# A change to a kernel

A Trainium2 kernel in raw Bass. Each change is traced through the code before it is run; then its result is given, and at the end why.

## The inputs

From the reference program:

~~~python
D_MODEL = 1024
BATCH = 1
SEQ = 512
DEPTH = 2
HEAD_DIM = 64
A_Q_HEADS = 8
A_KV_HEADS = 2
A_RADIUS = 128
B_HEADS = 4
B_V_DIM = 2 * HEAD_DIM
C_PATTERNS = ((128, 1), (512, 4), (2048, 16))
C_HEADS = 8
D_HEADS = 8
D_Q_RANK = 384
D_KV_RANK = 256
D_NOPE = 64
D_ROPE = 32
D_V = 64
ROPE_THETA = 10000.0
N_BRANCH = 4
BRANCH_WIDTH = 512
D_FF = 2816
CONV_WIDTH = 3
Q_BLOCK = 128
EPS = 1e-6
NEG = -1e30
IN_SPLITS = (
    A_Q_HEADS * HEAD_DIM,
    A_KV_HEADS * HEAD_DIM,
    A_KV_HEADS * HEAD_DIM,
    2 * B_HEADS * HEAD_DIM,
    2 * B_HEADS * HEAD_DIM,
    B_HEADS * B_V_DIM,
    3 * len(C_PATTERNS) * C_HEADS * HEAD_DIM,
    D_Q_RANK,
    D_KV_RANK,
    D_ROPE,
    N_BRANCH * D_MODEL,
)
N_IN = sum(IN_SPLITS)
kernel_name = "hybrid_gated_parallel_attn_encoder"
_drawn_inputs = setup_inputs
def setup_inputs(seed: int = 0) -> dict:
    key = jax.random.key(seed)
    ks = iter(jax.random.split(key, 40))
    f32 = jnp.float32
    L = DEPTH
    def nrm(shape, scale):
        return jax.random.normal(next(ks), shape, f32) * scale
    def gain(shape):
        return 1.0 + nrm(shape, 0.05)
    x = jax.random.normal(next(ks), (BATCH, SEQ, D_MODEL), f32)
    positions = (jnp.arange(SEQ, dtype=jnp.int32)[None, :]
                 + jax.random.randint(next(ks), (BATCH, 1), 0, 4096, dtype=jnp.int32))
    return {
        "x": x,
        "positions": positions,
        "norm1_g": gain((L, D_MODEL)),
        "w_in": nrm((L, D_MODEL, N_IN), D_MODEL ** -0.5),
        "a_q_norm": gain((L, HEAD_DIM)),
        "a_k_norm": gain((L, HEAD_DIM)),
        "a_sink": nrm((L, A_Q_HEADS), 0.5),
        "b_q_norm": gain((L, HEAD_DIM)),
        "b_k_norm": gain((L, HEAD_DIM)),
        "b_lam_q1": nrm((L, B_HEADS, HEAD_DIM), 0.1),
        "b_lam_k1": nrm((L, B_HEADS, HEAD_DIM), 0.1),
        "b_lam_q2": nrm((L, B_HEADS, HEAD_DIM), 0.1),
        "b_lam_k2": nrm((L, B_HEADS, HEAD_DIM), 0.1),
        "b_subln_g": gain((L, B_V_DIM)),
        "c_q_norm": gain((L, HEAD_DIM)),
        "c_k_norm": gain((L, HEAD_DIM)),
        "d_cq_norm": gain((L, D_Q_RANK)),
        "d_ckv_norm": gain((L, D_KV_RANK)),
        "d_w_uq": nrm((L, D_Q_RANK, D_HEADS * (D_NOPE + D_ROPE)), D_Q_RANK ** -0.5),
        "d_w_ukv": nrm((L, D_KV_RANK, D_HEADS * (D_NOPE + D_V)), D_KV_RANK ** -0.5),
        "d_q_norm": gain((L, D_NOPE + D_ROPE)),
        "d_k_norm": gain((L, D_NOPE + D_ROPE)),
        "w_branch": nrm((L, N_BRANCH, BRANCH_WIDTH, D_MODEL), BRANCH_WIDTH ** -0.5),
        "w_o": nrm((L, D_MODEL, D_MODEL), D_MODEL ** -0.5),
        "norm2_g": gain((L, D_MODEL)),
        "ffn_w_up": nrm((L, D_MODEL, 2 * D_FF), D_MODEL ** -0.5),
        "ffn_conv_w": nrm((L, CONV_WIDTH, 2 * D_FF), CONV_WIDTH ** -0.5),
        "ffn_conv_b": nrm((L, 2 * D_FF), 0.01),
        "ffn_w_down": nrm((L, D_FF, D_MODEL), D_FF ** -0.5),
    }
def setup_inputs(seed=0):
    import zlib
    import numpy as np
    out = dict(_drawn_inputs(seed))
    spreads = {}
    factors = {'a_q_norm': 7.418,
     'a_k_norm': 6.591,
     'a_sink': 8.0,
     'c_q_norm': 6.926,
     'c_k_norm': 6.854,
     'd_cq_norm': 8.0,
     'd_ckv_norm': 8.0,
     'd_q_norm': 8.0,
     'd_k_norm': 8.0,
     'ffn_conv_b': 5.657}
    for name, (base, spread) in spreads.items():
        noise = np.random.default_rng([zlib.crc32(name.encode()), seed]).standard_normal(out[name].shape)
        drawn = base * np.exp(spread * noise) if base else spread * noise
        out[name] = jnp.asarray(drawn.astype(out[name].dtype))
    for name, factor in factors.items():
        out[name] = (out[name] * factor).astype(out[name].dtype)
    return out
~~~

## The kernel

This version passes the check below. Parts that the changes do not touch are left out, as marked.

~~~python
import math
from contextlib import ExitStack
import numpy as np
import concourse.bass as bass
from concourse import mybir
F32 = mybir.dt.float32
F32R = mybir.dt.float32r
I32 = mybir.dt.int32
ALU = mybir.AluOpType
ACT = mybir.ActivationFunctionType
AXX = mybir.AxisListType.X
P = 128
DM, SEQ, DEPTH = 1024, 512, 2
TT = SEQ // P
DC = DM // P
HD = 64
# ... lines 17 to 20 left out
RES = 4
QR, KVR, NOPE, ROPE, DV = 384, 256, 64, 32, 64
# ... lines 23 to 30 left out
ROW = dict(norm1=0, norm2=8, cq=16, ckv=19, subln=21, aq=22, ak=23, bq=24, bk=25, cqn=26, ckn=27, dq=28, dk=29)
# ... lines 32 to 36 left out
C_SLOPES = [[2.0 ** (-8.0 * (j * 8 + i + 1) / 24) for i in range(8)] for j in range(3)]
def shape_constants():
# ... lines 39 to 48 left out
    for c in range(4):
        for half in range(2):
            rows = slice(64 * half, 64 * half + 64)
# ... lines 52 to 63 left out
class Signal:
    def __init__(self, handle, before, each, unit=1):
        self.handle, self.before, self.each, self.unit, self.n = handle, before, each, unit, 0
    def at(self, layer, k):
        return self.handle, self.unit * (layer * self.each + self.before + k)
    def up(self, own=None):
        self.n += 1
        if own is not None:
            own.last, own.k = self, self.n
        return self.handle, self.unit
class Own:
    def __init__(self, last, k=0):
        self.last, self.k = last, k
    def done(self, layer):
        return self.last.at(layer, self.k)
EACH = dict(
    raw_landed0=119, raw_landed1=119, hi_split=186, tile_split=186, tile_used=132, pj_ready=216, pj_act=108,
# ... lines 81 to 87 stand in the diff
    with ctx:
        _build(nc, io, ctx)
def _build(nc, io, ctx):
# ... lines 91 to 93 left out
    def signal(name, before=0, unit=1):
        s = Signal(ctx.enter_context(nc.semaphore(name)), before, EACH.get(name, 0), unit)
        signals[name] = s
        return s
# ... lines 98 to 106 left out
    rows = sb("rows", [P, 3, P])
# ... lines 108 to 115 left out
    stat = sb("stat", [P, 16, 32])
# ... lines 117 to 120 left out
    stage = work[:, 0:2048].rearrange("p (t n) -> p t n", t=4)
    sq = work[:, 2048:3072].rearrange("p (s n) -> p s n", s=2)
# ... lines 123 to 127 left out
    AD = 4096
# ... lines 129 to 138 left out
    merged = work[:, AD + 11776:AD + 15872].rearrange("p (c n) -> p c n", c=8)
# ... lines 140 to 144 left out
    gates = work[:, AD + 6144:AD + 8192].rearrange("p (t n) -> p t n", t=4)
# ... lines 146 to 156 left out
    raw_landed = [signal("raw_landed0", unit=16), signal("raw_landed1", unit=16)]
    hi_split = signal("hi_split")
    tile_split = signal("tile_split", before=2)
    tile_used = signal("tile_used", before=1)
    pj_ready = signal("pj_ready", before=1)
    pj_act = signal("pj_act")
    pj_dve = signal("pj_dve", before=8)
    sq_ready = signal("sq_ready")
    sq_used = signal("sq_used")
    normed = signal("normed")
    tp_ready = signal("tp_ready")
    tp_act = signal("tp_act", before=2)
    tp_dve = signal("tp_dve", before=2)
    s_ready = signal("s_ready")
    s_biased = signal("s_biased", before=1)
    p_ready = signal("p_ready")
    o_ready = signal("o_ready")
# ... lines 174 to 180 left out
    merged_sum = signal("merged_sum")
    merged_hi = signal("merged_hi")
    merged_lo = signal("merged_lo")
    conv_mid = signal("conv_mid")
    e_ready = signal("e_ready")
    hidden_val = signal("hidden_val")
    hidden_hi = signal("hidden_hi")
# ... lines 188 to 194 stand in the diff
    small_in = sem("small_in")
    setup_in = sem("setup_in")
# ... lines 197 to 202 left out
    rows_clear = sem("rows_clear")
# ... lines 204 to 249 left out
        for cb in range(2):
# ... lines 251 to 258 left out
    def all_keys(u):
        return 0, TT, TT // 2
    def near_keys(u):
# ... lines 262 to 265 left out
    def parameter_rows(layer):
        at = bass.ds(layer, 1)
        for name, key in (("norm1_g", "norm1"), ("norm2_g", "norm2"), ("d_cq_norm", "cq"), ("d_ckv_norm", "ckv"),
                          ("b_subln_g", "subln")):
            src = io[name][at].rearrange("a (r c) -> (a r) c", c=P)
# ... lines 271 to 278 stand in the diff
        yield rows[0:88, 1, :], conv_w[0:88, :]
        yield rows[0:44, 2, :], conv_w[88:132, :]
        yield rows[44:88, 2, :], io["ffn_conv_b"][at].rearrange("a (r c) -> (a r) c", c=P)
# ... lines 282 to 285 left out
    def _(sp):
        for dst, src in ((work[:, 512:1024].bitcast(I32), io["positions"][0, :].partition_broadcast(P)),
                         (work[:, 256:260].bitcast(I32), io["positions"].rearrange("a (t p) -> p (a t)", p=P)),
                         (work[:, 260:264].bitcast(I32), io["positions"].rearrange("a (p r) -> p (a r)", r=RES)),
# ... lines 290 to 295 stand in the diff
        with layers(sp) as l:
            for k, (pieces, chunks, cols, _last) in enumerate(weight_tiles(l)):
                sp.wait_ge(*tile_split.at(l, k - 1))
                dst = raw[:, k % 2, 0:chunks * cols].rearrange("p (c n) -> p c n", c=chunks)
                for at, n, src in pieces:
                    sp.dma_start(dst[:, :, at:at + n], src).then_inc(*(raw_landed[k % 2]).up())
        sp.wait_ge(*pj_dve.at(DEPTH, 0))
        sp.dma_start(io["y"].rearrange("a (t p) n -> p (a t) n", p=P), x_sb).then_inc(out_done, 16)
# ... lines 304 to 331 left out
    def _(pe):
        mm = nc.tensor.matmul
        pe.wait_ge(small_in, 16 * 4)
        with layers(pe) as l:
            n_tile, n_group, n_unit, n_normed = [0], [0], [0], [0]
# ... lines 337 to 391 left out
            def norm_transposes():
# ... lines 393 to 395 left out
                for c in range(DC):
# ... lines 397 to 405 left out
                    dst = norm_bank(g0, c)
# ... lines 407 to 433 left out
            def attention(n, scores_of, values_of, keys=all_keys, started=0, tile_out=None):
                if not started:
                    transposed_out()
                    pe.wait_ge(*pj_act.at(l, taken[pj_act]))
                first, group = n_unit[0], {}
                for step in range(started, n + 3):
                    if step < n:
                        if step >= 2:
                            pe.wait_ge(*s_biased.at(l, first + step - 1))
                        score(step, scores_of)
                    if 2 <= step < n + 2:
                        u = step - 2
                        pe.wait_ge(*p_ready.at(l, first + u + 1))
                        group[u] = n_group[0]
                        lo, hi, _mid = keys(u)
                        transposes([probs[:, u % 2, P * k:P * k + P] for k in range(lo, hi)], at=lo)
                    if step >= 3:
                        u = step - 3
                        pe.wait_ge(*tp_act.at(l, group[u] + 1))
                        pe.wait_ge(*tp_dve.at(l, group[u] + 1))
                        if u >= 2:
                            pe.wait_ge(*o_out.at(l, first + u - 1))
                        elif started and u == 0:
                            pe.wait_ge(*pj_act.at(l, taken[pj_act]))
                            pe.wait_ge(*pj_dve.at(l, taken[pj_dve]))
                        for out, st, mv, start, stop in values_of(u, OB[u % 2], probsT[:, u % 2, :]):
                            last = mm(out, st, mv, start=start, stop=stop)
                        last.then_inc(*o_ready.up())
                    if tile_out and step >= 12 and (step - 12) % 8 == 0:
                        tile_out((step - 12) // 8)
                n_unit[0] += n
                holder[2] = holder[3] = (o_out, n_unit[0])
# ... lines 466 to 527 left out
            attention(32, lambda u, out: [(out[:], qD[0:DQK, u % 8, P * (u // 8):P * (u // 8) + P], kD[0:DQK, u % 8, :])],
                      dense_values(lambda u, k: vD[:, k, DV * (u % 8):DV * (u % 8) + DV], DV),
                      tile_out=lambda t: normed_transposes(out_tiles(t)))
# ... lines 531 to 537 left out
            attention(32, a_scores,
                      dense_values(lambda u, k: vA[:, k, HD * ((u % 8) // 4):HD * ((u % 8) // 4) + HD], HD, near_keys),
                      keys=near_keys, started=2, tile_out=lambda t: normed_transposes(out_tiles(t)))
# ... lines 541 to 551 left out
            for cb in range(2):
                block(4, tokens_out(H), pj_dve,
                      before=lambda i, b: pe.wait_ge(*merged_lo.at(l, 2 * i + 2)) if cb == 0 and b == 0 else None)
            chunks_out = norm_transposes()
            hidden = 0
            for group in UP_GROUPS:
                for b in range(group):
                    block(4, features_out(H), pj_dve, before=chunks_out if hidden == 0 and b == 0 else None)
                for cb in range(2):
                    block(group, tokens_out(G), pj_dve,
                          before=lambda i, b: pe.wait_ge(*hidden_lo.at(l, hidden + 2 * i + 2)) if cb == 0 and b == 0 else None)
                hidden += 2 * group
    @block_.scalar
# ... lines 565 to 571 stand in the diff
            a(bias_b[:, t, :], work[:, 1024:1536], ACT.Abs, bias=stat[:, 0, t:t + 1]).then_inc(setup_act, 1)
        for r in range(RES):
            a(work[:, 2048 + P * r:2048 + P * r + P], work[:, 1024:1536].rearrange("p (i r) -> p r i", r=RES)[:, r, :], ACT.Abs,
# ... lines 575 to 578 left out
        a(trig[:, 1, :, :].rearrange("p t n -> p (t n)"), trig_abs, ACT.Sin).then_inc(setup_act, 1)
        act.wait_ge(x_in, 16)
        act.wait_ge(rows_clear, 1)
        act.wait_ge(setup_act, 11)
        with layers(act) as l:
            n_ready, n_group, n_unit, n_dve, n_merged = [0], [0], [0], [0], [0]
            own = Own(act_step)
            def ready():
                n_ready[0] += 1
                act.wait_ge(*pj_ready.at(l, n_ready[0]))
                return PJ[(n_ready[0] - 1) % 4]
            def group():
                n_group[0] += 1
                act.wait_ge(*tp_ready.at(l, n_group[0]))
                return TP[(n_group[0] - 1) % 2]
            L = bass.ds(l, 1)
            def direct(dst, src):
                act.dma_start(dst, src, allow_slow_non_contiguous=True).then_inc(*direct_in.up())
            keep = x_keep.rearrange("(t p) n -> p t n", p=P)
            def staged_squares(width, extra=None, view=lambda s: s, before=None):
                for t in range(4):
                    if before is not None:
# ... lines 601 to 623 stand in the diff
                act.wait_ge(*own.done(l))
                a(dst, src[:, :].rearrange("p (c n) -> p c n", c=4), ACT.Copy, **kw).then_inc(*tp_act.up(own))
            def squares(added):
                for half in range(2):
                    for t in range(4):
                        act.wait_ge(*pj_dve.at(l, added + 4 * half + t + 1))
# ... lines 630 to 648 left out
            def attention(n, started=0, tile_out=None, keys=all_keys, **kw):
                first = n_unit[0]
                for step in range(started, n + 3):
                    if 2 <= step < n + 2:
                        u = step - 2
                        lo, _hi, mid = keys(u)
                        src = group()
                        if u >= 2:
                            act.wait_ge(*o_ready.at(l, first + u - 1))
                        a(probsT[:, u % 2, P * lo:P * mid], src[:, P * lo:P * mid], ACT.Copy).then_inc(*tp_act.up(own))
                    if step < n:
                        exps(step, keys=keys, **kw)
                    if tile_out and step >= 12 and (step - 12) % 8 == 0:
                        tile_out((step - 12) // 8)
                n_unit[0] += n
            def gates_out():
# ... lines 665 to 668 left out
                for m in range(4):
                    src = ready()
                    act.wait_ge(*own.done(l))
                    a(gates[:, m, :], src[:, :], ACT.Tanh, scale=0.5).then_inc(*pj_act.up(own))
            def branch_skipped():
                n_ready[0] += 4
                n_dve[0] += 4
            def gates_and_branch(order, start=lambda: None):
                for cb in range(2):
# ... lines 678 to 683 stand in the diff
                return gTh[:, 0:4, P * t:P * t + P]
            squares(-8)
            src = group()
            act.wait_ge(*own.done(l))
            a(prm[:, 0:NROW], src[:, 0:NROW], ACT.Copy).then_inc(*act_step.up(own))
            act.wait_ge(*own.done(l))
            a(prm[:, NROW:NROW + 88], src[:, P:P + 88], ACT.Copy).then_inc(*tp_act.up(own))
            norm_out(ROW["norm1"])
            act.dma_start(keep, x_sb).then_inc(*x_moved.up())
            for n, name in enumerate(("d_q_norm", "d_k_norm")):
                direct(rope_rows[:, n, :], io[name][L, NOPE:DQK].broadcast_to([P, ROPE]))
            direct(sink[:], io["a_sink"][L, :].broadcast_to([P, 8]))
# ... lines 696 to 703 stand in the diff
                    act.wait_ge(*x_moved.at(l, 1))
                    act.wait_ge(*gains_in.at(l, 1))
                if j == 1:
                    act.wait_ge(*o_out.at(l, 32))
                    act.dma_start(c0_keep.rearrange("(t p) n -> p t n", p=P), oN).then_inc(*c0_moved.up())
                    for n in range(2):
                        act.dma_start(c0_stats[n].rearrange("(t p) h -> p t h", p=P),
                                      stat[:, 12 + n, :].rearrange("p (t h) -> p t h", t=4)).then_inc(*c0_moved.up())
# ... lines 712 to 718 left out
                if j == 1:
                    act.wait_ge(*c0_moved.at(l, 3))
                    act.dma_start(oC[:, 0, :, :], c0_keep.rearrange("(p r) n -> p r n", r=RES)).then_inc(*c0_moved.up())
                    for n in range(2):
                        act.dma_start(stat[:, 5 + 3 * n, :].rearrange("p (r h) -> p r h", r=RES),
                                      c0_stats[n].rearrange("(p r) h -> p r h", r=RES)).then_inc(*c0_moved.up())
                for t in range(4):
                    half_out(lambda c0, c1: kT[:, c0:c1, P * t:P * t + P], same=prm[:, ROW["ckn"]:ROW["ckn"] + 1])
# ... lines 727 to 733 stand in the diff
                attention(8 if j else 32, started=2, **kw)
            act.wait_ge(*c_diff.at(l, 1))
            act.wait_ge(*own.done(l))
            a(stat[:, 12:15, :], stat[:, 12:15, :], ACT.Exp).then_inc(*c_exp.up(own))
            staged_squares(512, extra=lambda t, src: (vA[:, t, :], src[:, P:2 * P]),
                           before=lambda r: hi_out(gTh[:, 0:4, :].rearrange("p c (i r) -> p r c i", r=RES)[:, r]))
# ... lines 740 to 760 left out
            for hb in range(2):
                staged_squares(512, extra=lambda t, src: (
                    vD[:, t, 256 * hb:256 * hb + 256].rearrange("p (h n) -> p h n", h=4),
                    src[:, :].rearrange("p (h n) -> p h n", h=4)[:, :, NOPE:P]),
                    view=lambda s: s.rearrange("p (h n) -> p h n", h=4)[:, :, 0:NOPE])
# ... lines 766 to 782 left out
            staged_squares(512)
            for t in range(4):
# ... lines 785 to 791 stand in the diff
            act.wait_ge(*o_ready.at(l, n_unit[0]))
            act.wait_ge(*x_moved.at(l, 1))
            act.dma_start(x_sb, keep).then_inc(*x_moved.up())
# ... lines 795 to 829 left out
    def _(dve):
# ... lines 831 to 861 left out
        su(v.tensor_tensor(bias_a, bias_a, bias_b, ALU.add))
        su(v.tensor_tensor(bias_c0, bias_c0, bias_b, ALU.add))
        dist = work[:, 2048:2560].rearrange("p (r n) -> p r n", r=4)
        for n in range(2):
            su(v.tensor_tensor(bias_c12[:, n, :].rearrange("p (r n) -> p r n", r=4), dist,
                               work[:, P * n:P * n + P].unsqueeze(1).to_broadcast([P, RES, P]), ALU.add))
        dve.wait_ge(x_in, 16)
        with layers(dve) as l:
            n_ready, n_group, n_unit, n_hi = [0], [0], [0], [0]
            own = Own(pj_dve)
            def ready():
                n_ready[0] += 1
                dve.wait_ge(*pj_ready.at(l, n_ready[0]))
                return PJ[(n_ready[0] - 1) % 4]
            def group():
                n_group[0] += 1
                dve.wait_ge(*tp_ready.at(l, n_group[0]))
                return TP[(n_group[0] - 1) % 2]
            def rsqrt(n, means):
# ... lines 881 to 888 left out
                for _i in range(3):
# ... lines 890 to 894 left out
                    v.scalar_tensor_tensor(y, t, 1.5, y, ALU.add, ALU.mult).then_inc(*dve_step.up(own))
            def sums(outs, before=None):
                for t in range(4):
                    if before is not None:
                        before(t)
# ... lines 900 to 906 stand in the diff
            def over(col, n):
                return col.unsqueeze(2).to_broadcast([P, col.shape[1], n])
            def head_norm():
# ... lines 910 to 926 stand in the diff
                dve.wait_ge(*tp_act.at(l, n_group[0]))
                dve.wait_ge(*own.done(l))
                v.scalar_tensor_tensor(lo, src[:, :].rearrange("p (c n) -> p c n", c=4), gain_col, hi.bitcast(F32), ALU.mult, ALU.subtract).then_inc(*tp_dve.up(own))
            def normalise():
                dve.wait_ge(*ssum.at(l, n_hi[0] + 8))
# ... lines 932 to 939 left out
            def norm_out(row):
                g0 = n_group[0]
                for c in range(DC):
                    group()
                    src = norm_bank(g0, c)
                    dve.wait_ge(*tp_act.at(l, n_group[0]))
                    v.scalar_tensor_tensor(hTl[:, c, :], src[:, :], prm[:, row + c:row + c + 1], hTh[:, c, :].bitcast(F32), ALU.mult, ALU.subtract).then_inc(*tp_dve.up(own))
            def bias_step(u, biased):
                dve.wait_ge(*s_ready.at(l, n_unit[0] + u + 1))
# ... lines 949 to 955 stand in the diff
                        bias_step(step, biased)
                    if 2 <= step < n + 2:
                        u = step - 2
                        _lo, hi, mid = keys(u)
                        src = group()
                        if u >= 2:
                            dve.wait_ge(*o_ready.at(l, first + u - 1))
                        dve.wait_ge(*tp_act.at(l, n_group[0]))
                        v.tensor_copy(probsT[:, u % 2, P * mid:P * hi], src[:, P * mid:P * hi]).then_inc(*tp_dve.up(own))
                    if step >= 3:
# ... lines 966 to 971 stand in the diff
            def biased_dense(bias_t, slopes, floor=None, head=lambda u: u % 8, keys=all_keys, mins=5):
                def biased(u, src, dst):
                    lo, hi, _mid = keys(u)
# ... lines 975 to 977 left out
                    v.tensor_tensor_reduce(out=dst[:, cols], in0=src[:, cols], in1=bias_t[:, u // 8, cols], scale=slopes[head(u)], scalar=start, accum_out=stat[:, mins, u:u + 1], op0=ALU.add, op1=ALU.min).then_inc(*s_biased.up(own))
# ... lines 979 to 982 left out
            def dense_out(with_sink=False):
                def out(u, src):
                    keep_outputs(u, src)
                    if u % 8 < 7:
                        return
                    t = u // 8
                    den = stat[:, 8, 8 * t:8 * t + 8]
                    if with_sink:
                        dve.wait_ge(*own.done(l))
                        v.tensor_tensor(den, den, stat[:, 11, 8 * t:8 * t + 8], ALU.add).then_inc(*dve_step.up(own))
                    dve.wait_ge(*own.done(l))
                    v.reciprocal(stat[:, 4, 16:24], den).then_inc(*dve_step.up(own))
                    o = heads(otok[:, t % 2, :], 8)
                    dve.wait_ge(*own.done(l))
                    v.tensor_tensor(o, o, over(stat[:, 4, 16:24], HD), ALU.mult).then_inc(*normed.up(own))
                return out
            def tile_steps(t, gain_col=1.0):
                lo_out(gTl[:, 0:4, P * t:P * t + P], gTh[:, 0:4, P * t:P * t + P], gain_col)
# ... lines 1001 to 1017 stand in the diff
                    if cb == 1:
                        start()
# ... lines 1020 to 1026 stand in the diff
                v.scalar_tensor_tensor(hTl[:, c, :], merged[:, c, :], 0.5, hTh[:, c, :].bitcast(F32), ALU.mult, ALU.subtract).then_inc(*merged_lo.up(own))
            n_act = [0]
            normalise()
            dve.wait_ge(*params_in.at(l, 0))
            src = group()
            dve.wait_ge(*tp_act.at(l, 1))
            dve.wait_ge(*own.done(l))
            v.tensor_copy(prm[:, NROW + 88:NROW + 176], src[:, 256:344]).then_inc(*tp_dve.up(own))
            dve.wait_ge(*tp_act.at(l, 1))
            for at, n, key in ((0, 4, "aq"), (4, 4, "bq"), (8, 12, "cqn")):
                dve.wait_ge(*own.done(l))
                v.tensor_scalar(gain[:, at:at + n], consts[:, 128 + at:128 + at + n], prm[:, ROW[key]:ROW[key] + 1], None, ALU.mult).then_inc(*dve_step.up(own))
# ... lines 1039 to 1041 left out
            for j in range(3):
# ... lines 1043 to 1047 left out
                if j == 0:
# ... lines 1049 to 1053 left out
                    for n in range(2):
# ... lines 1055 to 1057 left out
                        v.tensor_reduce(lam[:, 4 * n:4 * n + 4], heads(lam_in[:, 2 * n, :], 4), AXX, ALU.add).then_inc(*(lam_dot if n else dve_step).up(own))
                head_norm()
                if j == 0:
                    dve.wait_ge(*lam_exp.at(l, 1))
                    dve.wait_ge(*own.done(l))
                    v.scalar_tensor_tensor(lam[:, 0:4], lam[:, 4:8], lamc[:, 0:1], lam[:, 0:4], ALU.subtract, ALU.subtract).then_inc(*dve_step.up(own))
                for t in range(4):
                    half_out(lambda c0, c1: kT[:, c0:c1, P * t:P * t + P], same=prm[:, ROW["ckn"]:ROW["ckn"] + 1])
                n_ready[0] += 12
                n_act[0] += 12
                if j == 0:
                    def keep(u, src):
                        v.tensor_copy(oN[:, u // 8, HD * (u % 8):HD * (u % 8) + HD], src[:, 0:HD]).then_inc(*o_out.up(own))
                    biased = biased_dense(bias_c0, C_SLOPES[0], keys=near_keys, mins=12)
                else:
                    def biased(h, src, dst):
                        for r in range(RES):
                            dve.sem_inc(waits_met, 1)
                            v.tensor_tensor_reduce(out=dst[:, P * r:P * r + P], in0=src[:, P * r:P * r + P], in1=bias_c12[:, j - 1, P * r:P * r + P], scale=C_SLOPES[j][h], scalar=MASKED, accum_out=stat[:, 5 + j, 8 * r + h:8 * r + h + 1], op0=ALU.add, op1=ALU.min).then_inc(*(s_biased if r == 3 else dve_step).up(own))
# ... lines 1077 to 1114 left out
            for t in range(4):
                for dup in range(2):
                    dve.wait_ge(*own.done(l))
                    v.tensor_tensor(kdup[:, t, :].rearrange("p (g d n) -> p g d n", g=2, d=2)[:, :, dup, :], heads(stage[:, t, 0:P], 2), over(stat[:, 2, 2 * t:2 * t + 2], HD), ALU.mult).then_inc(*dve_step.up(own))
                dve.wait_ge(*own.done(l))
                v.tensor_scalar(stage[:, t, 256:512], stage[:, t, 256:512], stat[:, 2, 8 + t:9 + t], None, ALU.mult).then_inc(*normed.up(own))
            for t in range(4):
                src = group()
                dve.wait_ge(*tp_act.at(l, n_group[0]))
                for c in range(2):
                    dve.wait_ge(*own.done(l))
                    v.scalar_tensor_tensor(gTl[:, LAT_KV + c, P * t:P * t + P], src[:, 256 + P * c:384 + P * c], prm[:, ROW["ckv"] + c:ROW["ckv"] + c + 1], gTh[:, LAT_KV + c, P * t:P * t + P].bitcast(F32), ALU.mult, ALU.subtract).then_inc(*(tp_dve if c else dve_step).up(own))
            n_ready[0] += 4
            n_act[0] += 4
            def rope(out1, out2, x1, x2, cos, sin, tmp1, tmp2, last=dve_step):
                tt = v.tensor_tensor
                dve.wait_ge(*own.done(l))
                tt(tmp1, x1, sin, ALU.mult).then_inc(*dve_step.up(own))
                dve.wait_ge(*own.done(l))
# ... lines 1134 to 1144 left out
            for t in range(4):
# ... lines 1146 to 1148 left out
                v.tensor_scalar(stage[:, t, 0:QR], stage[:, t, 0:QR], stat[:, 2, t:t + 1], None, ALU.mult).then_inc(*normed.up(own))
            rt = [rope_tmp[:, 64 * n:64 * n + 64].rearrange("p (t n) -> p t n", t=4) for n in range(2)]
            rope(krr[:, :, 0:16], krr[:, :, 16:32], krr[:, :, 0:16], krr[:, :, 16:32], trig[:, 1, :, :], trig[:, 0, :, :], *rt)
            for t in range(4):
                src = group()
                dve.wait_ge(*tp_act.at(l, n_group[0]))
                for c in range(3):
                    dve.wait_ge(*own.done(l))
                    v.scalar_tensor_tensor(gTl[:, LAT_Q + c, P * t:P * t + P], src[:, P * c:P * c + P], prm[:, ROW["cq"] + c:ROW["cq"] + c + 1], gTh[:, LAT_Q + c, P * t:P * t + P].bitcast(F32), ALU.mult, ALU.subtract).then_inc(*(tp_dve if c == 2 else dve_step).up(own))
            n_ready[0] += 4
            n_act[0] += 4
            gates_skipped()
            for hb in range(2):
                sums(lambda t, s: [(stat[:, 0, 4 * t:4 * t + 4], heads(s[:, 0:384], 4))])
# ... lines 1163 to 1169 stand in the diff
                v.tensor_tensor(rot, rot, rope_rows[:, 0:1, :].unsqueeze(1).to_broadcast([P, 4, 4, ROPE]), ALU.mult).then_inc(*dve_step.up(own))
                cs = [trig[:, n, :, :].unsqueeze(2).to_broadcast([P, 4, 4, 16]) for n in (1, 0)]
                tmp = [rope_tmp[:, 256 * n:256 * n + 256].rearrange("p (t h n) -> p t h n", t=4, h=4) for n in range(2)]
                rope(rot[:, :, :, 0:16], rot[:, :, :, 16:32], rot[:, :, :, 0:16], rot[:, :, :, 16:32], *cs, *tmp, last=normed)
                n_ready[0] += 4
                n_act[0] += 4
                if hb == 0:
                    branch_out(0, 0)
                for t in range(4):
                    half_out(lambda c0, c1: qD[0:DQK, 4 * hb + c0:4 * hb + c1, P * t:P * t + P], same=gain[0:DQK, 21:22], m=DQK)
# ... lines 1180 to 1194 stand in the diff
                if hb == 0:
                    branch_out(0, 1)
                for t in range(4):
                    half_out(lambda c0, c1: kD[0:DQK, 4 * hb + c0:4 * hb + c1, P * t:P * t + P],
                             same=prm[0:DQK, ROW["dk"]:ROW["dk"] + 1], m=DQK)
            def biased_d(u, src, dst):
                v.tensor_scalar(dst, src[:, :], 1.0, MASKED, ALU.mult, ALU.min, accum_out=stat[:, 5, u:u + 1]).then_inc(*s_biased.up(own))
            attention(32, biased_d, dense_out(), tile_out=tile_steps)
            tile_steps(3)
            head_norm()
            for t in range(4):
                half_out(lambda c0, c1: qT[:, c0:c1, P * t:P * t + P], lambda c: gain[:, c:c + 1])
            n_ready[0] += 4
# ... lines 1208 to 1214 stand in the diff
                half_out(lambda c0, c1: qT[:, c0:c1, P * t:P * t + P], lambda c: gain[:, 4 + c:5 + c])
            head_norm()
            for t in range(4):
                half_out(lambda c0, c1: kT[:, c0:c1, P * t:P * t + P], same=prm[:, ROW["bk"]:ROW["bk"] + 1])
            n_ready[0] += 12
            n_act[0] += 12
            biased = biased_dense(bias_b, B_SLOPES, head=lambda u: (u % 8) // 2)
            gates_and_branch(2, lambda: [bias_step(u, biased) for u in range(2)])
            def out_b(u, src):
                t, h, m = u // 8, (u % 8) // 2, u % 2
                o = oB[:, t, P * h:P * h + P]
# ... lines 1226 to 1230 left out
                else:
                    dve.wait_ge(*own.done(l))
# ... lines 1233 to 1239 stand in the diff
                dve.wait_ge(*own.done(l))
                v.tensor_reduce(stat[:, 0, 4 * t:4 * t + 4], heads(sq[:, t % 2, :], 4), AXX, ALU.add).then_inc(*dve_step.up(own))
            rsqrt(16, [(0, 16, P)])
            for t in range(4):
                o = heads(oB[:, t, :], 4)
                dve.wait_ge(*own.done(l))
                v.tensor_tensor(o, o, over(stat[:, 2, 4 * t:4 * t + 4], P), ALU.mult).then_inc(*normed.up(own))
# ... lines 1247 to 1295 left out
def kernel(**inputs):
# ... lines 1297 to 1301 left out
    arrays, io = {}, {}
    given = {name: _np.ascontiguousarray(inputs[name]) for name in _INS}
    given.update(shape_constants())
    for name, a in given.items():
        arrays[f"in_{name}"] = a
        io[name] = nc.dram_tensor(f"in_{name}", a.shape, _mybir.dt.from_np(a.dtype), kind="ExternalInput").ap()
    io["y"] = nc.dram_tensor("out_y", (1, SEQ, DM), _mybir.dt.from_np(_np.dtype("float32")), kind="ExternalOutput").ap()
    build(nc, io)
    return _run(nc, [arrays], core_ids=[0]).results[0]["out_y"]
~~~

## The check

Each version is built for the chip and then run in the instruction-level simulator with its race detector on. The run must end, and the outputs must be finite and agree with the reference within bounds. A version can fail by a data race, a semaphore race, a deadlock, NaN or inf, wrong values, a read of memory that it has not written, or a refusal by the build. The simulator fills memory that was never written with NaN and refuses most reads of bytes that still belong to an earlier tile.

## Change 1, to the kernel above

~~~diff
--- before.py
+++ after.py
@@ -81,7 +81,7 @@
     pj_dve=108, sq_ready=60, sq_used=60, normed=78, tp_ready=237, tp_act=237, tp_dve=237, s_ready=144,
     s_biased=144, p_ready=144, o_ready=144, o_out=144, gains_in=1, ssum=16, lam_dot=1, lam_exp=1, c_diff=1,
     c_exp=1, merged_sum=24, merged_hi=8, merged_lo=8, conv_mid=44, e_ready=22, hidden_val=22, hidden_hi=22,
-    hidden_lo=22, act_step=129, dve_step=531, params_in=22, direct_in=8, x_moved=2, c0_moved=6,
+    hidden_lo=22, act_step=129, dve_step=525, params_in=16, direct_in=8, x_moved=2, c0_moved=6,
 )
 def build(nc, io):
     ctx = ExitStack()
@@ -188,7 +188,7 @@
     hidden_lo = signal("hidden_lo")
     act_step = signal("act_step", before=1)
     dve_step = signal("dve_step", before=1)
-    params_in = signal("params_in", before=22, unit=16)
+    params_in = signal("params_in", before=16, unit=16)
     direct_in = signal("direct_in", unit=16)
     x_moved = signal("x_moved", unit=16)
     c0_moved = signal("c0_moved", unit=16)
@@ -271,8 +271,8 @@
             yield rows[ROW[key]:ROW[key] + src.shape[0], 0, :], src
         for name, key in (("a_q_norm", "aq"), ("a_k_norm", "ak"), ("b_q_norm", "bq"), ("b_k_norm", "bk"),
                           ("c_q_norm", "cqn"), ("c_k_norm", "ckn")):
-            for half in range(2):
-                yield rows[ROW[key]:ROW[key] + 1, 0, HD * half:HD * half + HD], io[name][at, :]
+            yield (rows[ROW[key]:ROW[key] + 1, 0, :].rearrange("p (a n) -> p a n", a=2),
+                   io[name][at, :].unsqueeze(1).to_broadcast([1, 2, HD]))
         yield rows[ROW["dq"]:ROW["dq"] + 1, 0, 0:NOPE], io["d_q_norm"][at, 0:NOPE]
         yield rows[ROW["dk"]:ROW["dk"] + 1, 0, 0:NOPE], io["d_k_norm"][at, 0:NOPE]
         conv_w = io["ffn_conv_w"][at].rearrange("a k (r c) -> (a k r) c", c=P)
@@ -290,6 +290,9 @@
                          (consts[:], io["k_consts"])):
             sp.dma_start(dst, src, allow_slow_non_contiguous=True).then_inc(small_in, 16)
         sp.dma_start(x_sb, io["x"].rearrange("a (t p) n -> p (a t) n", p=P)).then_inc(x_in, 16)
+        sp.wait_ge(rows_clear, 1)
+        for dst, src in list(parameter_rows(0))[6:]:
+            sp.dma_start(dst, src, allow_slow_non_contiguous=True).then_inc(params_in.handle, params_in.unit)
         for dst, src in ((bias_a, io["k_mask_a"]), (bias_c0, io["k_mask_c0"]),
                          (work[:, 0:256].rearrange("p (m n) -> p m n", m=2), io["k_mask_c12"])):
             sp.dma_start(dst, src).then_inc(setup_in, 16)
@@ -565,7 +568,7 @@
     def _(act):
         a = nc.scalar.activation
         act.wait_ge(rows_clear, 1)
-        for dst, src in parameter_rows(0):
+        for dst, src in list(parameter_rows(0))[:6]:
             act.dma_start(dst, src, allow_slow_non_contiguous=True).then_inc(params_in.handle, params_in.unit)
         act.wait_ge(setup_dve, 4)
         for t in range(4):
@@ -601,23 +604,18 @@
                         before(t)
                     src = ready()
                     if extra is not None:
-                        act.wait_ge(*own.done(l))
                         a(*extra(t, src), ACT.Copy).then_inc(*act_step.up(own))
-                    act.wait_ge(*own.done(l))
-                    a(stage[:, t, 0:width], src[:, 0:width], ACT.Copy).then_inc(*pj_act.up(own))
                     if sq_ready.n >= 2:
                         act.wait_ge(*sq_used.at(l, sq_ready.n - 1))
-                    act.wait_ge(*own.done(l))
-                    a(view(sq[:, sq_ready.n % 2, 0:width]), view(stage[:, t, 0:width]), ACT.Square).then_inc(*sq_ready.up(own))
+                    a(view(sq[:, sq_ready.n % 2, 0:width]), view(src[:, 0:width]), ACT.Square).then_inc(*sq_ready.up(own))
+                    a(stage[:, t, 0:width], src[:, 0:width], ACT.Copy).then_inc(*pj_act.up(own))
             def half_out(dst, gain_of=None, same=None, m=P):
                 src = group()
                 if same is not None:
-                    act.wait_ge(*own.done(l))
                     a(dst(0, 2), src[0:m, 0:2 * P].rearrange("p (c n) -> p c n", c=2), ACT.Copy, scale=same).then_inc(*tp_act.up(own))
                 else:
                     for c in range(2):
-                        act.wait_ge(*own.done(l))
-                        a(dst(c, c + 1), src[0:m, P * c:P * c + P].unsqueeze(1), ACT.Copy, scale=gain_of(c)).then_inc(*(tp_act if c else act_step).up(own))
+                            a(dst(c, c + 1), src[0:m, P * c:P * c + P].unsqueeze(1), ACT.Copy, scale=gain_of(c)).then_inc(*(tp_act if c else act_step).up(own))
             def hi_out(dst, gain_col=None):
                 kw = {} if gain_col is None else dict(scale=gain_col)
                 src = group()
@@ -678,6 +676,9 @@
                     gates_out()
                     if cb == 1:
                         start()
+                    elif order == 1:
+                        for dst, src in parameter_rows((DEPTH - 1) - l):
+                            act.dma_start(dst, src, allow_slow_non_contiguous=True).then_inc(*params_in.up())
                     branch_skipped()
                     n_merged[0] += 4
             def oT(t):
@@ -696,8 +697,6 @@
             direct(lamc[:], io["k_lam"][L, :].broadcast_to([P, 2]))
             for n, name in enumerate(("b_lam_q1", "b_lam_k1", "b_lam_q2", "b_lam_k2")):
                 direct(lam_in[:, n, :], io[name][L].rearrange("a h n -> a (h n)").broadcast_to([P, 256]))
-            for dst, src in parameter_rows((DEPTH - 1) - l):
-                act.dma_start(dst, src, allow_slow_non_contiguous=True).then_inc(*params_in.up())
             for j in range(3):
                 staged_squares(512)
                 if j == 0:
@@ -727,7 +726,6 @@
                 kw = dict(subs=4, mins=5 + j, sums=8 + j) if j else dict(mins=12, sums=13, keys=near_keys)
                 for t in range(4):
                     src = ready()
-                    act.wait_ge(*own.done(l))
                     a(vB[:, t, :], src[:, :], ACT.Copy).then_inc(*pj_act.up(own))
                     if t < 2:
                         exps(t, **kw)
@@ -785,7 +783,6 @@
                 half_out(lambda c0, c1: kT[:, c0:c1, P * t:P * t + P], same=prm[:, ROW["bk"]:ROW["bk"] + 1])
             for t in range(4):
                 src = ready()
-                act.wait_ge(*own.done(l))
                 a(vB[:, t, :], src[:, :], ACT.Copy).then_inc(*pj_act.up(own))
             gates_and_branch(2, lambda: [exps(u) for u in range(2)])
             attention(32, started=2)
@@ -900,7 +897,6 @@
                     dve.wait_ge(*sq_ready.at(l, sq_used.n + 1))
                     parts = outs(t, sq[:, sq_used.n % 2, :])
                     for k, (dst, src) in enumerate(parts):
-                        dve.wait_ge(*own.done(l))
                         v.tensor_reduce(dst, src, AXX, ALU.add).then_inc(*(sq_used if k == len(parts) - 1 else dve_step).up(own))
             def heads(ap, h, w=None):
                 return ap.rearrange("p (h n) -> p h n", h=h)
@@ -910,17 +906,16 @@
                 sums(lambda t, s: [(stat[:, 0, 8 * t:8 * t + 8], heads(s, 8))])
                 rsqrt(32, [(0, 32, HD)])
                 for t in range(4):
-                    dve.wait_ge(*own.done(l))
+                    if t == 0:
+                        dve.wait_ge(*own.done(l))
                     v.tensor_tensor(heads(stage[:, t, :], 8), heads(stage[:, t, :], 8), over(stat[:, 2, 8 * t:8 * t + 8], HD), ALU.mult).then_inc(*normed.up(own))
             def half_out(dst, gain_of=None, same=None, m=P):
                 src = group()
                 dve.wait_ge(*tp_act.at(l, n_group[0]))
                 if same is not None:
-                    dve.wait_ge(*own.done(l))
                     v.tensor_scalar(dst(2, 4), src[0:m, 2 * P:4 * P].rearrange("p (c n) -> p c n", c=2), same, None, ALU.mult).then_inc(*tp_dve.up(own))
                 else:
                     for c in (2, 3):
-                        dve.wait_ge(*own.done(l))
                         v.tensor_scalar(dst(c, c + 1), src[0:m, P * c:P * c + P].unsqueeze(1), gain_of(c), None, ALU.mult).then_inc(*(tp_dve if c == 3 else dve_step).up(own))
             def lo_out(lo, hi, gain_col=1.0):
                 src = group()
@@ -949,7 +944,7 @@
                 if u >= 2:
                     dve.wait_ge(*p_ready.at(l, n_unit[0] + u - 1))
                 biased(u, SB[u % 2], scores[:, u % 2, :])
-            def attention(n, biased, out, started=0, keys=all_keys, tile_out=None):
+            def attention(n, biased, out, started=0, keys=all_keys, tile_out=None, merges=()):
                 first = n_unit[0]
                 for step in range(started, n + 3):
                     if step < n:
@@ -966,6 +961,8 @@
                         u = step - 3
                         dve.wait_ge(*o_ready.at(l, first + u + 1))
                         out(u, OB[u % 2][:, 0:256])
+                        if u < len(merges):
+                            merge(*merges[u])
                     if tile_out and step >= 12 and (step - 12) % 8 == 0:
                         tile_out((step - 12) // 8)
                 n_unit[0] += n
@@ -1001,17 +998,18 @@
             def gates_skipped():
                 n_ready[0] += 4
                 n_act[0] += 4
-            def branch_out(order, cb):
+            def branch_out(order, cb, later=()):
                 dve.wait_ge(*pj_act.at(l, n_act[0]))
                 for m in range(4):
                     src = ready()
-                    c = 4 * cb + m
-                    dst = merged[:, c, :] if order == 0 else gates[:, m, :]
-                    dve.wait_ge(*own.done(l))
+                    dst = merged[:, 4 * cb + m, :] if order == 0 else gates[:, m, :]
                     v.scalar_tensor_tensor(dst, gates[:, m, :], 1.0, src[:, :], ALU.add, ALU.mult).then_inc(*pj_dve.up(own))
-                    if order:
-                        dve.wait_ge(*own.done(l))
-                        v.tensor_tensor(merged[:, c, :], merged[:, c, :], dst, ALU.add).then_inc(*merged_sum.up(own))
+                    if order and m not in later:
+                        merge(cb, m)
+            def merge(cb, m):
+                c = 4 * cb + m
+                dve.wait_ge(*own.done(l))
+                v.tensor_tensor(merged[:, c, :], merged[:, c, :], gates[:, m, :], ALU.add).then_inc(*merged_sum.up(own))
             def gates_and_branch(order, start=lambda: None):
                 for cb in range(2):
                     gates_skipped()
@@ -1020,7 +1018,7 @@
                     if cb == 1 and order == 3:
                         for c in range(4):
                             merged_split(c)
-                    branch_out(order, cb)
+                    branch_out(order, cb, later=(2, 3) if cb == 1 and order < 3 else ())
             def merged_split(c):
                 dve.wait_ge(*merged_hi.at(l, c + 1))
                 dve.wait_ge(*own.done(l))
@@ -1163,7 +1161,8 @@
                 rsqrt(16, [(0, 16, DQK)])
                 for t in range(4):
                     q = heads(stage[:, t, 0:384], 4)
-                    dve.wait_ge(*own.done(l))
+                    if t == 0:
+                        dve.wait_ge(*own.done(l))
                     v.tensor_tensor(q, q, over(stat[:, 2, 4 * t:4 * t + 4], DQK), ALU.mult).then_inc(*dve_step.up(own))
                 rot = stage[:, :, 0:384].rearrange("p t (h n) -> p t h n", h=4)[:, :, :, NOPE:DQK]
                 dve.wait_ge(*own.done(l))
@@ -1180,15 +1179,15 @@
             gates_skipped()
             for hb in range(2):
                 sums(lambda t, s: [(stat[:, 0, 4 * t:4 * t + 4], heads(s, 4)[:, :, 0:NOPE])])
-                for t in range(4):
-                    dve.wait_ge(*own.done(l))
-                    v.tensor_scalar(stat[:, 0, 4 * t:4 * t + 4], stat[:, 0, 4 * t:4 * t + 4], stat[:, 4, 8 + t:9 + t], None, ALU.add).then_inc(*dve_step.up(own))
+                total = stat[:, 0, 0:16].rearrange("p (t h) -> p t h", t=4)
+                dve.wait_ge(*own.done(l))
+                v.tensor_tensor(total, total, over(stat[:, 4, 8:12], 4), ALU.add).then_inc(*dve_step.up(own))
                 rsqrt(16, [(0, 16, DQK)])
                 for t in range(4):
                     k = heads(stage[:, t, :], 4)
-                    dve.wait_ge(*own.done(l))
+                    if t == 0:
+                        dve.wait_ge(*own.done(l))
                     v.tensor_tensor(k[:, :, 0:NOPE], k[:, :, 0:NOPE], over(stat[:, 2, 4 * t:4 * t + 4], NOPE), ALU.mult).then_inc(*dve_step.up(own))
-                    dve.wait_ge(*own.done(l))
                     v.tensor_tensor(k[:, :, NOPE:DQK], krr[:, t:t + 1, :].to_broadcast([P, 4, ROPE]), over(stat[:, 2, 4 * t:4 * t + 4], ROPE), ALU.mult).then_inc(*normed.up(own))
                 n_ready[0] += 4
                 n_act[0] += 4
@@ -1208,7 +1207,8 @@
             n_act[0] += 4
             biased = biased_dense(bias_a, A_SLOPES, floor=lambda u: sink[:, u % 8:u % 8 + 1], keys=near_keys)
             gates_and_branch(1, lambda: [bias_step(u, biased) for u in range(2)])
-            attention(32, biased, dense_out(with_sink=True), started=2, keys=near_keys, tile_out=tile_steps)
+            attention(32, biased, dense_out(with_sink=True), started=2, keys=near_keys, tile_out=tile_steps,
+                      merges=((1, 2), (1, 3)))
             tile_steps(3)
             head_norm()
             for t in range(4):
@@ -1233,7 +1233,7 @@
                     v.tensor_tensor(stat[:, 4, 0:1], stat[:, 4, 0:1], lam[:, h:h + 1], ALU.mult).then_inc(*dve_step.up(own))
                     dve.wait_ge(*own.done(l))
                     v.scalar_tensor_tensor(o, src[:, 0:P], stat[:, 4, 0:1], o, ALU.mult, ALU.add).then_inc(*o_out.up(own))
-            attention(32, biased, out_b, started=2)
+            attention(32, biased, out_b, started=2, merges=((1, 2), (1, 3)))
             for t in range(4):
                 dve.wait_ge(*own.done(l))
                 v.tensor_tensor(sq[:, t % 2, :], oB[:, t, :], oB[:, t, :], ALU.mult).then_inc(*dve_step.up(own))
~~~

### Trace

1. Hunks in order.
 - EACH: `dve_step` 531 to 525, `params_in` 22 to 16.
 - `params_in` signal: `before` 22 to 16.
 - `parameter_rows`: six gain rows written by one DMA each with a repeated DRAM source.
 - SP prologue: waits `rows_clear`, then issues items 6 onwards of the rows. ACT prologue: items 0 to 5.
 - ACT `staged_squares`: Square now reads the PJ bank and comes before the Copy into `stage`; three own-waits go.
 - ACT `half_out`, both `vB` copies: own-waits go.
 - ACT `gates_and_branch`: next-layer rows are loaded at order 1, cb 0; the load near the layer start goes.
 - DVE `sums`, `head_norm`, `half_out`: own-waits go or stay only for t == 0.
 - DVE `attention` gains `merges`; `branch_out` defers merges m = 2, 3 at cb 1, order < 3.
 - DVE q and k paths of D: own-waits thinned; four `tensor_scalar` adds become one `tensor_tensor`.
 - Calls for orders 1 and 2 pass `merges=((1, 2), (1, 3))`.

2. Counts of `params_in`. The yields are 5 for the norms, 6 for the gains, 2 for dq and dk, 2 for conv_w and 1 for conv_b: 16. Before they were 5+12+2+3 = 22. The prologue gives 6 on ACT and 10 on SP. `dve.wait_ge(*params_in.at(l, 0))` at l = 0 asks for 16·16 = 256, the full total of all sixteen DMAs, so a mixture of issuing queues cannot meet it early. In the layer `elif order == 1` is reached once, at cb 0, adding 256 and giving 512 for l = 1. The counts agree.

3. Can the in-layer load overwrite `rows` while the transposes of this layer read it? The start of the layer has ACT take `src = group()` for `prm`, a wait on `tp_ready`; the load is issued far later on the same queue. DVE takes its columns from the transposed bank `src[:, 256:344]`, not from `rows`. The move only makes the gap longer.

4. Shape of the gain DMA. `io[name][at, :]` is [1, 64], unsqueezed to [1, 1, 64] and broadcast to [1, 2, 64]. The destination row is [1, 128] viewed as [1, 2, 64]. A source may repeat elements, by the Trainium skill's DMA page, while every destination element is named once. SP's new wait needs `rows_clear`, whose producer is in lines left out; ACT already waited for it first. Nothing printed makes that producer wait for SP's later loads.

5. Count of `dve_step`. The k path loses 4 adds for each of two hb, 8 in all, and gains one each, 2 in all: 531 − 6 = 525. The q and k multiplies keep their increments. The merges keep `merged_sum`, 8 per order over three orders = 24. Orders 1 and 2 defer two and run two at u = 0 and u = 1 of the attention. No total is short.

6. Operands of the merged add: `total` is [P, 4, 4] over stat row 0, and `over(stat[:, 4, 8:12], 4)` is [P, 4, 4] with row t holding column 8+t. That is the former scalar for each t. It follows an own-wait after the reductions, so the values are ready.

7. Now `staged_squares`, by hand for one call with t = 0..3. The former order was
 `a(stage[:, t, 0:width], src..., ACT.Copy).then_inc(*pj_act.up(own))`, an own-wait, then the Square with `sq_ready`. So `sq_ready` number t+1 implied that `stage[:, t]` was complete.
 The new order is Square(0), Copy(0), Square(1), Copy(1), Square(2), Copy(2), Square(3), Copy(3). The Square signals `sq_ready`, the Copy signals `pj_act`.
 Is the bank safe for PE? Its release is on the last of the reads, and ScalarE's queue is strict FIFO in the Trainium skill's PSUM page. The Square input is now PSUM, which ScalarE may read. That part stands.
 What does DVE wait for before it touches `stage`?

8. DVE `head_norm`: `sums` runs t = 0..3, each with `dve.wait_ge(*sq_ready.at(l, sq_used.n + 1))`. Let the base be 0 for the first call. The last wait is for `sq_ready` 4, the completion of Square(3). Copy(0) to Copy(2) precede Square(3) on ACT, so they can be argued finished. Copy(3) is issued after Square(3), and its only increment is `pj_act`.
 Then `rsqrt(32, ...)`, then for t = 0 an own-wait, and
 `v.tensor_tensor(heads(stage[:, t, :], 8), heads(stage[:, t, :], 8), ...)` for t = 0..3. At t = 3 this reads and writes `stage[:, 3, :]`, 512 fp32 per partition, exactly the bytes Copy(3) writes.

9. Does another wait close it? The own-wait is DVE's own `dve_step`. The printed `sums` passes no `before` here. `pj_act` is waited on by DVE in `branch_out`, which comes after the head norm and for another count. `sq_used` runs the other way, from DVE to ACT, and its latest value needed by Square(3) frees a `sq` slot only. PE does not signal DVE in this span. Some lines of `rsqrt` are left out; its printed part is DVE arithmetic on `dve_step`, and it is also used after B's squares, where no ACT copy is involved. The old code needed no `pj_act` wait there, since `sq_ready` carried it, and the change adds none. So Copy(3) and the multiply at t = 3 are unordered across two engines.

10. The same hole recurs elsewhere. In the D q path the multiply on `stage[:, t, 0:384]` follows the same `sums` and `rsqrt`, with t = 3 uncovered. The k path does likewise with width 512. The chain of Newton steps probably takes longer than one ACT copy, so values would most likely come out right; that is timing, not order.

11. Remaining thinned waits. In the k path the two multiplies write disjoint columns 0:64 and 64:96, and both read `stat` row 2 finished before the t = 0 wait. `half_out` on either engine reads PSUM plus gains written much earlier, with waits in between, and writes separate chunks. The `vB` copies read distinct PJ banks. A deferred `merge` waits own-done first and reads `gates[:, 2]` or `gates[:, 3]`, which ACT rewrites only at the next gates; the guarding lines of `gates_out` are left out.

12. Weighing. Counts, shapes and deferred merges hold as far as printed. The Square-before-Copy swap takes the only carrier of the ordering for `stage[:, 3, :]`, met at the first `head_norm` of layer 0, on every schedule as a missing edge. The forecast is a data race between ACT's Copy into `stage[:, 3, :]` and DVE's multiply in place. The residual doubt lies in the unseen lines of `rsqrt`.

Verdict before the run: it fails with a data race (chance of passing: 14 in 100).

### Result

The version failed with a data race.

~~~text
RaceCondition: Single-core race (core 0)
READ(s_work) without proper synchronization with prior op WRITE(s_work) which is Activation instruction #52, but this READ is only synchronized with Activation instructions through #51.
Prior Instruction I-21157 : ACT Activation out=[dt.float32@s_work_set+1536:[[19968, 128], [1, 512]]] in=[dt.float32@bank3_set:[[512, 128], [1, 512]], 0, 1, 0] func=ActivationFunctionType.Copy  update:S[pj_act]++1
Current Instruction I-27373 : DVE TensorTensor out=[dt.float32@s_work_set+1536:[[19968, 128], [1, 512]]] in=[dt.float32@s_work_set+1536:[[19968, 128], [1, 512]], dt.float32@s_stat_set+88:[[512, 128], [1, 8], [0, 64]]] op=AluOpType.mult  update:S[normed]++1
~~~

## Trying a fix

Step 8 found it: ACT `Copy` #52 into `stage[:, 3, :]` (`s_work` +1536, `update:S[pj_act]++1`) follows the Square, so `sq_ready` covers only #51 for DVE's multiply. A `pj_act` wait inside `sums` also serves step 10's paths.

~~~diff
--- before.py
+++ after.py
@@ -192,4 +192,5 @@
     direct_in = signal("direct_in", unit=16)
     x_moved = signal("x_moved", unit=16)
+    stage_copied = {}
     c0_moved = signal("c0_moved", unit=16)
     small_in = sem("small_in")
@@ -610,4 +611,5 @@
                     a(view(sq[:, sq_ready.n % 2, 0:width]), view(src[:, 0:width]), ACT.Square).then_inc(*sq_ready.up(own))
                     a(stage[:, t, 0:width], src[:, 0:width], ACT.Copy).then_inc(*pj_act.up(own))
+                    stage_copied[sq_ready.n] = pj_act.n
             def half_out(dst, gain_of=None, same=None, m=P):
                 src = group()
@@ -896,4 +898,6 @@
                         before(t)
                     dve.wait_ge(*sq_ready.at(l, sq_used.n + 1))
+                    if t == 3:
+                        dve.wait_ge(*pj_act.at(l, stage_copied[sq_used.n + 1]))
                     parts = outs(t, sq[:, sq_used.n % 2, :])
                     for k, (dst, src) in enumerate(parts):
~~~

The recorded `pj_act` number belongs to the Copy paired with the fourth Square, so every consumer after `sums` is ordered behind all four copies. That Copy needs nothing further from DVE, so no cycle arises, and no increment total changes. The number is available only if the ACT body is built before the DVE body, as their source order suggests. A second fault among the thinned own-waits or deferred merges, beside left-out lines, is the main doubt. Chance of passing: 74 in 100.

The patched version passed the check.

The pass confirms that `stage_copied` is filled before `sums` reads it and that the race detector reports no second race; the patched version was not run on a chip. The patch cures the fault, with no total altered. The wait stands before the fourth reduction, which reads only `sq`, so that reduction and `rsqrt` no longer overlap Copy(3); a wait before the first use of `stage` would do. The thinned own-waits and deferred merges were checked only together, not one by one.

## Why change 1 failed

In the kernel before the change the Copy came first, an own-wait followed, and the Square read `stage`, so `sq_ready` implied the Copy and DVE needed no wait of its own on it.

The deciding rule, in the Trainium skill's overview, is that engines run in parallel, ordered only by semaphores, and that unsynced access is a real hazard. A chip is therefore exposed, though `rsqrt` in between likely hides it (not run).

The trace in hindsight. The forecast was right. Steps 7 and 8 decided it, and both hold.

Step 9 rests partly on left-out lines, those of `rsqrt` and PE; the message settles that neither gave an order. Step 2 takes ACT's order 1 call as made, though only its order 2 call is printed. Step 11 leaves the guard of `gates_out` open, and step 4 the producer of `rows_clear`; the patched version keeps those parts and passed.

Step 10's further places, the D q and k paths, were not reached by the failing run. The patched version orders them too, because both use `sums`.

To carry over. When two instructions on one engine are swapped and the semaphore stays on the one that used to come last, list every buffer that its waiters touch and check that the write of each still lies at or before the increment, or that another wait covers it as in the patch, above all for the last trip, which no later increment covers.
